# A change to a kernel

A Trainium2 kernel in raw Bass. Each change is traced through the code before it is run; then its result is given, and at the end why.

## The inputs

From the reference program:

~~~python
D_MODEL = 1024
BATCH = 1
SEQ = 512
DEPTH = 1
GLA_HEADS = 4
GLA_DK = 128
GLA_DV = 256
GLA_GATE_RANK = 16
GLA_TAU = 16.0
GLA_CHUNK = 64
NSA_HEADS = 8
NSA_GROUPS = 2
NSA_REP = NSA_HEADS // NSA_GROUPS
NSA_DH = 64
NSA_CMP_LEN = 32
NSA_CMP_STRIDE = 16
NSA_SLC_LEN = 64
NSA_N_SEL = 16
NSA_WINDOW = 512
NSA_Q_BLOCK = 128
D_FF = 2816
RMS_EPS = 1e-6
NEG = -1e30
GLA_QK_W = GLA_HEADS * GLA_DK
GLA_V_W = GLA_HEADS * GLA_DV
NSA_Q_W = NSA_HEADS * NSA_DH
NSA_KV_W = NSA_GROUPS * NSA_DH
NSA_GATE_W = NSA_HEADS * 3
IN_SPLITS = (GLA_QK_W, GLA_QK_W, GLA_V_W, GLA_V_W, GLA_GATE_RANK,
             NSA_Q_W, NSA_KV_W, NSA_KV_W, NSA_KV_W, NSA_KV_W, NSA_KV_W, NSA_KV_W,
             NSA_GATE_W, D_MODEL, D_MODEL)
IN_WIDTH = 4 * GLA_QK_W // 2 + 2 * GLA_V_W + GLA_GATE_RANK + NSA_Q_W + 6 * NSA_KV_W + NSA_GATE_W + 2 * D_MODEL
GRID_W = 64
D_MIX = D_MODEL
D_CONV = D_MIX // 2
D_ATTN = D_MIX - D_CONV
HEAD_DIM = 64
N_HEADS = D_ATTN // HEAD_DIM
CONV_WIDTH = 31
def setup_inputs(seed=0):
    out = dict(first_inputs(seed))
    for name, value in second_inputs(seed + 1).items():
        if name != "x":
            out[name + "_2"] = value
    return out
def setup_inputs(seed=0):
    import zlib
    import numpy as np
    out = dict(_drawn_inputs(seed))
    spreads = {}
    factors = {'nsa_cmp_pe_k': 8.0,
     'norm1_g_2': 8.0,
     'q_norm_g_2': 8.0,
     'k_norm_g_2': 8.0,
     'rpb_2': 8.0,
     'dw_bias_2': 20.001,
     'conv_ln_g_2': 29.197,
     'conv_ln_b_2': 31.276,
     'norm2_g_2': 5.865}
    for name, (base, spread) in spreads.items():
        noise = np.random.default_rng([zlib.crc32(name.encode()), seed]).standard_normal(out[name].shape)
        drawn = base * np.exp(spread * noise) if base else spread * noise
        out[name] = jnp.asarray(drawn.astype(out[name].dtype))
    for name, factor in factors.items():
        out[name] = (out[name] * factor).astype(out[name].dtype)
    return out
~~~

## The kernel

This version passes the check below. Parts that the changes do not touch are left out, as marked.

~~~python
import functools
from contextlib import ExitStack
import numpy as np
import concourse.bass as bass
from concourse import mybir
ALU = mybir.AluOpType
ACT = mybir.ActivationFunctionType
F32 = mybir.dt.float32
F32R = mybir.dt.float32r
I32 = mybir.dt.int32
AX = mybir.AxisListType
P = 128
S = 512
TT = S // P
# ... lines 15 to 23 left out
NH, NG, DH = 8, 2, 64
# ... lines 25 to 29 left out
GW, GR, NAC = 64, 8, 16
NACH = 16
QC = 16
KC = 32
TAPS = 31
HP = TAPS // 2
BM = 2 * KC - QC
KEY_BASE = [min(max(QC * i - NAC // 2, 0), GW - KC) for i in range(4)]
# ... lines 38 to 76 left out
FIRST_SLOT = (8, 13, 18, 23)
STEP_AT = {FIRST_SLOT[s // TT] + s % TT: s for s in range(4 * TT)}
SUMS_AT, SPREAD_AT, VALUES_AT = {6: 0, 11: 1, 16: 2, 19: 3}, {7: 0, 12: 1, 17: 2}, {10: 0, 15: 1, 18: 2}
# ... lines 80 to 85 left out
ONE_BANK = range(10, 13)
# ... lines 87 to 97 left out
CT_COLS = [("ident", P), ("ones", P), ("sel", KD * NACH), ("reset", S), ("causal", P), ("bias0", S), ("bias1", S),
           ("biasc", TT * NG * NCP), ("maskc", TT * NG * NCP)]
CT_AT, _n = {}, 0
for _name, _w in CT_COLS:
    CT_AT[_name] = (_n, _w)
    _n += _w
NCT = _n
def constants():
    c = np.zeros((P, NCT), np.float32)
    def put(name, a):
        at, w = CT_AT[name]
# ... lines 109 to 111 left out
    put("ones", np.ones((P, P)))
    put("sel", np.arange(NACH)[None, None] == 2 * np.arange(KD)[None, :, None] + (p // DH)[:, :, None])
    t = np.arange(S)[None]
    put("reset", np.broadcast_to((t % CH != 0), (P, S)))
# ... lines 116 to 128 left out
def grid_bias(rpb):
    out = np.full((QC, GR, 3, NH, KC, GR), NEG, np.float32)
    for pat, i in enumerate((0, 1, 3)):
        for c in range(QC):
            col = QC * i + c
            first = min(max(col - NAC // 2, 0), GW - NAC)
            k0, b0 = first - KEY_BASE[i], first - col + NAC - 1
            for r in range(GR):
                out[c, r, pat, :, k0:k0 + NAC] = rpb[:, GR - 1 - r:2 * GR - 1 - r, b0:b0 + NAC].transpose(0, 2, 1)
    return out.reshape(P, 3, NH, KC * GR)
def two_blocks_kernel(nc, A):
    with ExitStack() as ctx:
        def sb(name, shape, dt=F32, scope=ctx):
            return scope.enter_context(nc.sbuf_tensor(name, shape, dt))
        sems = {}
        def sem(name):
# ... lines 145 to 150 stand in the diff
        head_roots_ = sb("head_roots", [P, 3, 4 * TT])
        sb("to_a_row", [P, ROW - (FIRST // 4 + NCT + -(-NPV // 8) * 8 + 64) % ROW])
        xT = sb("xT", [P, KD, S])
        raw = sb("raw", [P, 2, CW])
        wH = sb("wH", [P, 2, CW], F32R)
# ... lines 156 to 162 left out
        with ExitStack() as over:
            keys_too = sb("keys_too", [P, S], F32R, over)
        nt_ = sb("nt_", [P, S])
        ssum = sb("ssum", [P, S])
        sc1 = ExitStack()
        with ExitStack() as over:
            sb("under_keys", [P, MISC, S], F32, over)
            keys = sb("keys", [P, KWT + 1 - MISC, S], F32R, over)
# ... lines 171 to 177 left out
        w2k = sb("w2k", [P, DH], F32, sc1)
        w2v = sb("w2v", [P, DH], F32, sc1)
# ... lines 180 to 182 left out
        with ExitStack() as early:
            sb("under_kin", [P, 2, S], F32, early)
            kin = sb("kin", [P, 2, CST, NG, NCMP], F32, early)
            w1k = sb("w1k", [P, CST, DH], F32, early)
            w1v = sb("w1v", [P, CST, DH], F32, early)
# ... lines 188 to 190 left out
        with ExitStack() as gla:
# ... lines 192 to 203 left out
        with ExitStack() as nsa:
# ... lines 205 to 215 left out
        with ExitStack() as mrg:
# ... lines 217 to 225 left out
        with ExitStack() as ffn:
# ... lines 227 to 229 left out
        with ExitStack() as sc2:
            pk = sb("pk", [P, 8, S], F32, sc2)
# ... lines 232 to 234 left out
            bmk = sb("bmk", [P, 3, NH, KC * GR], F32, sc2)
            p2 = sb("p2", [P, 3, 2, GR * KC], F32, sc2)
# ... lines 237 to 244 left out
        def slot_of(kind, n):
            return {"a": 0, "g": 1, "q": 2 + 2 * (n % 2), "k": 3 + 2 * (n % 2), "v": 6 + n % 2}[kind]
        def columns_first(a):
            return a.rearrange("p (c r) -> p r c", r=GR)
        def by_column(a):
            return a.rearrange("p (r c) -> p c r", r=GR)
        def rows_first(a):
            return a.rearrange("p (r c) -> p r c", r=GR)
        B = [ctx.enter_context(nc.psum_tensor(f"bank{i}", [P, S], F32)) for i in range(8)]
# ... lines 254 to 257 left out
        def cst(name):
            at, w = CT_AT[name]
            return ct[:, at:at + w]
        def vec(name, i=0):
            return pv[:, PV_AT[name] + i:PV_AT[name] + i + 1]
        ident, ones = cst("ident"), cst("ones")
# ... lines 264 to 272 left out
        def windows(j):
            at, out = 0, []
            for br, i in WINDOWS[j]:
                out.append((br, i, slice(at, at + (i + 1) * P)))
# ... lines 277 to 284 left out
        def gates_of(r, j):
            (br, i), last = WINDOWS[j][0], WINDOWS[j][-1]
            if len(WINDOWS[j]) == 1:
                return gview_of(r)[:, 1 + br, i:i + 1, :]
            return gview_of(r)[:, 1 + br, i:last[1] + 1:last[1] - i, :] if last[0] == br else gview_of(r)[:, 1 + br:2 + last[0], i, :]
# ... lines 290 to 308 left out
        group_rows = [slice(g * DH, (g + 1) * DH) for g in range(NG)]
# ... lines 310 to 312 left out
        def in1_bank(t):
            return {4: 6, 5: 7, 6: 5, 7: 4}.get(t, t % NBANK)
        def gu1_bank(t):
            return {4: 6, 5: 7, 6: 5, 7: 4}.get(t, (PH["gu1"].t0 + t) % NBANK)
        block = ctx.enter_context(nc.Block())
        @block.sync
        def _(sp):
# ... lines 320 to 327 left out
            for p in PH.values():
                n4 = p.nt // 4
                if p.c0 == 0:
# ... lines 331 to 340 left out
                    sp.dma_start(ct[:, 0:2 * P], A["ct"][:, 0:2 * P]).then_inc(sem("ones_landed"), 16)
# ... lines 342 to 363 left out
        def _(pool):
# ... lines 365 to 409 left out
                    low((m + 2 * h + 1) % 2, m + 2 * h + 2)
                    head_root(h + 1)
            pool.wait_ge(sem("gla_fin"), 2 * GH)
            lows(m + 2 * GH - 1, PH["gu1"].c0 + 2)
            lows(PH["gu1"].c0 + 2, i2 + 2)
# ... lines 415 to 420 stand in the diff
                    pool.wait_ge(sem("conv_add"), u + 1)
                    pool.tensor_tensor(yT[:, 3, :], yT[:, 3, :], tmp[:, u % 2, :], ALU.add)\
                        .then_inc(sem("conv_add"), 1)
            for t in range(1, NT2 + 1):
                low((i2 + t + 1) % 2, i2 + t + 2)
# ... lines 426 to 429 left out
        def _(act):
            act.dma_start(pv[:], A["pv"]).then_inc(sem("pv_landed"), 16)
            act.preload_act_table_set("natural_log_exp_and_others")
            def high(c_slot, landed, used):
# ... lines 434 to 436 left out
                act.activation(wH[:, c_slot, :], raw[:, c_slot, :], ACT.Copy).then_inc(sem("w_hi"), 1)
            def ahead(p, j, it=0, last=False):
                if last and p.c0 + p.nc4 * (p.nt // 4 - 1) + j + 2 >= NCHUNK:
# ... lines 440 to 445 left out
                act.activation(wH[:, s, :], raw[:, s, :], ACT.Copy).then_inc(sem("w_hi"), 1)
            def ahead_beside(p, j, it, per):
# ... lines 448 to 450 left out
                act.activation(wH[:, s, :], raw[:, s, :], ACT.Copy).then_inc(sem("w_hi"), 1)
            def gemm(p, evict=None, mid=None, sums=None):
                def body(it, tiles, base, last=False, mid=None):
                    q = 0
                    for t in range(tiles):
                        while q < p.last_chunk(t):
# ... lines 457 to 459 left out
                            ahead(p, base * p.nc4 // 4 + q, it, last)
# ... lines 461 to 470 left out
                elif p.name == PHASES[-1][0]:
# ... lines 472 to 490 left out
            def high_of_x(use, gain, ready=None, norm=None, beside=False, kts=range(KD)):
                for kt in kts:
                    if ready is not None:
                        act.wait_ge(sem(ready), kt + 1)
                    act.activation(aH[:, kt, :], xT[:, kt, :], ACT.Copy, scale=vec(gain, kt))\
# ... lines 496 to 500 left out
            def load_constants(part):
                a, b = ((2 * P + (NCT - 2 * P) * (part + u) // 3) for u in range(2))
                act.dma_start(ct[:, a:b], A["ct"][:, a:b]).then_inc(sem("ct_landed"), 16)
# ... lines 504 to 507 left out
            def high_of_first(kt):
                act.wait_ge(sem(f"x_landed{kt if kt < 2 else kt // 2 * 2}"), 16)
                act.activation(aH[:, kt, :], xT[:, kt, :], ACT.Copy, scale=vec("g_mix_pre", kt)).then_inc(sem("h1_hi"), 1)
# ... lines 511 to 516 left out
            act.activation(wH[:, 0, 0:HALF], raw[:, 0, 0:HALF], ACT.Copy).then_inc(sem("first_hi"), 1)
# ... lines 518 to 520 left out
            act.activation(wH[:, 0, HALF:CW], raw[:, 0, HALF:CW], ACT.Copy).then_inc(sem("w_hi"), 1)
# ... lines 522 to 544 left out
            for j in range(4):
# ... lines 546 to 548 left out
                if j == 2:
                    act.dma_start(w1k[:], A["w1k"].rearrange("p (l o) -> p l o", o=DH)).then_inc(sem("small_landed"), 16)
                if j == 3:
                    act.dma_start(w1v[:], A["w1v"].rearrange("p (l o) -> p l o", o=DH)).then_inc(sem("small_landed"), 16)
# ... lines 553 to 560 left out
            act.activation(alpha_w[0:ALPHA_ROWS], wa2, ACT.Copy).then_inc(sem("alpha_split"), 1)
            for row in ALPHA_AT[0:2]:
                act.activation(alpha_x[row:row + 32], pj[0:32, MISC, :], ACT.Copy).then_inc(sem("alpha_split"), 1)
# ... lines 564 to 568 left out
            def high_of_keys(br):
                for g, rows in enumerate(group_rows):
                    for half in (rows, group_rows[1 - g]):
                        act.activation(KX[br, g, 0][half], KSRC[br][rows], ACT.Copy).then_inc(sem("keys_hi"), 1)
# ... lines 573 to 600 left out
            def values_of_gla(h):
                act.activation(vS[:], v_by_token[:, :, bass.ds(h * DV, DV)], ACT.Copy).then_inc(sem("gla_vS"), 1)
# ... lines 603 to 646 left out
            def probabilities(r, j):
                k = r * (PER_R - 1) + j - 1
                done = maxima_before(r, j)
                for g in range(NG):
                    for u, (_, _, cols) in enumerate(windows(j)):
# ... lines 652 to 656 left out
            def over_sums(r, j):
                k = r * (PER_R - 1) + j - 1
                act.wait_ge(sem("nsa_gsc"), k + 1)
                for g in range(NG):
                    for u, (_, _, cols) in enumerate(windows(j)):
                        p = pS[:, k % 2, g, cols]
                        act.activation(p, p, ACT.Copy, scale=gsc[:, k % 2, u, g:g + 1]).then_inc(sem("nsa_p"), 1)
            def heads_out(r):
                act.wait_ge(sem("nsa_pv"), (r + 1) * PER_R)
                act.activation(pj[:, NQ + r, :], B[OBANK[r % 2]][:], ACT.Copy).then_inc(sem("nsa_out"), 1)
            for s, (r, j) in enumerate(NSTEPS):
# ... lines 668 to 682 left out
                for n in TANH_AT.get(s, ()):
# ... lines 684 to 690 left out
            for kt in range(KD):
                if kt == OG_ROOM:
                    act.wait_ge(sem("chunk_done"), PH["mgn"].c0 + 2 * KD)
                act.activation(aH[:, kt, :], pj[:, GRR + kt, :], ACT.Copy).then_inc(sem("og_hi"), 1)
# ... lines 695 to 699 left out
            def gate_and_split():
                gate(sgn, 2 * KD)
                act.wait_ge(sem("nsa_out"), NR)
                for kt in range(KD // 2):
                    act.activation(onH[:, kt, :], pj[:, NQ + kt, :], ACT.Copy).then_inc(sem("on_hi"), 1)
            gemm(PH["pg"], mid=(lambda: gate(sg, KD), gate_and_split))
            def high_mix(it, t):
                act.wait_ge(sem("pn_mix"), it * 4 + (t + 1))
                act.activation(aH[:, bass.ds(it * 4 + t, 1), :], B[(PH["pn"].t0 + t) % NBANK][:].unsqueeze(1), ACT.Copy)\
# ... lines 709 to 722 left out
            def swiglu(p, before, norm, by_k=False):
# ... lines 724 to 726 left out
                def high_f(it, j):
                    act.wait_ge(sem("ff_f"), it * 2 + (before + j + 1))
                    act.activation(fH[:, bass.ds(it * 2 + j, 1), :], tmp[:, j, :].unsqueeze(1), ACT.Copy)\
# ... lines 730 to 771 left out
            def gate_of_conv(n):
                act.activation(pk[:, slot_of("g", n), :], pk[:, slot_of("g", n), :], ACT.Sigmoid).then_inc(sem("glu_sig"), 1)
                if n:
                    act.preload_act_table_set("natural_log_exp_and_others")
            def square_of_head(kind, pp):
# ... lines 777 to 780 left out
                act.activation(sq[:, "qk".index(kind), :], pk[:, slot_of(kind, pp), :], ACT.Square).then_inc(sem("qk_sq"), 1)
            def head_roots(pp):
# ... lines 783 to 785 left out
                act.activation(hroot, B[6][:, 0:4 * TT], ACT.Ln, scale=1.0 / DH, bias=vec("eps")).then_inc(sem("qk_ln"), 1)
                act.wait_ge(sem("qk_ln"), pp + 1)
                act.activation(hroot, hroot, ACT.Exp, scale=-0.5).then_inc(sem("qk_exp"), 1)
            def head_roots_wide(pp):
                act.wait_ge(sem("qk_root"), pp + 1)
                for of in range(2):
                    act.activation(hwide[:, of].rearrange("p t (h d) -> p t h d", h=2),
# ... lines 793 to 798 stand in the diff
                    act.activation(p2[:, s % 3, hf, :], p2[:, s % 3, hf, :], ACT.Exp, scale=-1.0, bias=nm2[:, s, hf:hf + 1],
                                   accum_out=rs2[:, s, hf:hf + 1]).then_inc(sem("na_exp"), 1)
            def over_sums(s):
                act.wait_ge(sem("na_rec"), s + 1)
                for hf in range(2):
                    act.activation(p2[:, s % 3, hf, :], p2[:, s % 3, hf, :], ACT.Copy, scale=rs2[:, s, hf:hf + 1])\
                        .then_inc(sem("na_p"), 1)
            def values(pp, half):
# ... lines 807 to 809 left out
                act.activation(VS[:, pp % 2, 2 * half:2 * half + 2],
                               B[6 if pp < 3 else 4][:].rearrange("p (i v d) -> p i v d", i=2, v=2), ACT.Copy).then_inc(sem("na_VS"), 1)
            def taps(u0, n):
                for u in range(u0, u0 + n):
                    act.wait_ge(sem("conv_add"), u)
                    act.activation(tmp[:, u % 2, :], up[:, 3, u:u + S], ACT.Copy, scale=pv[:, w + u:w + u + 1])\
                        .then_inc(sem("conv_mul"), 1)
            def conv_out(n):
# ... lines 818 to 820 left out
                act.activation(yT[:, TAP_CHANNELS[n], :], B[7][:], ACT.Copy).then_inc(sem("conv_out"), 1)
            def high_out(pp):
                act.wait_ge(sem("na_pv"), TT * (pp + 1))
                act.activation(rows_first(mH[:, pp, :]), columns_first(B[5][:]), ACT.Copy).then_inc(sem("na_hi"), 1)
            rsqrt(5, B[6][:], D, (sem("sum_ready"), 5), nr[:], B[5][:])
            act.preload_act_table_set("sigmoid_and_others")
            for t in range(1, NT2):
# ... lines 828 to 830 left out
                if t in SPREAD_AT:
                    head_roots_wide(SPREAD_AT[t])
# ... lines 833 to 849 left out
                if t in STEP_AT:
                    probabilities(STEP_AT[t])
                if t == 4:
                    act.wait_ge(sem("conv_in"), 2)
                    act.activation(yT[:, 3, :], up[:, 3, 0:S], ACT.Identity, scale=pv[:, w:w + 1], bias=vec("dw_bias", 3))\
                        .then_inc(sem("conv_mul"), 1)
                if 4 <= t < 4 + TAPS // 2:
                    taps(2 * t - 7, 2)
                if t in STEP_AT:
# ... lines 859 to 864 stand in the diff
                square(n5 + j, lambda: yT[:, j, :], wait=(sem("ln_cen"), j + 1))
                if j == 1:
                    head_roots_wide(3)
            ahead(p, NT2 - 1)
            q = PH["out2"]
            rsqrt(6, narrow(B[7]), S, (sem("sum_ready"), 7), root)
            act.preload_act_table_set("exp_and_others")
            def tanh_of_conv(j):
                act.wait_ge(sem("conv_x"), j + 1)
                act.activation(sq[:, j % 2, :], yT[:, j, :], ACT.Tanh, scale=0.5).then_inc(sem("conv_tanh"), 1)
            def high_of_conv(j):
                act.wait_ge(sem("conv_silu"), j + 1)
# ... lines 877 to 885 stand in the diff
            values(3, 0)
            ahead(q, 0)
            tanh_of_conv(2)
            probabilities(12)
            high_of_conv(2)
# ... lines 891 to 906 left out
            def square_and_high(t):
# ... lines 908 to 910 left out
                act.activation(aH[:, (t + 4) % KD, :], xT[:, t, :], ACT.Copy, scale=vec("g_norm2", t)).then_inc(sem("h4_hi"), 1)
# ... lines 912 to 925 left out
        def _(pe):
            def tile_products(p, it, base, tiles, H, L, first=None, mid=None, turn=0, after=None, order=None, alone=None, idle=False):
                for t in range(tiles):
# ... lines 929 to 933 left out
                    for k in range(p.k):
# ... lines 935 to 942 left out
                        block_ = slice(b * P, (b + 1) * P) if order is None else slice(order[k] * P, (order[k] + 1) * P)
# ... lines 944 to 975 left out
            def token_sums(out, src, start, stop):
                for t in range(TT):
                    mm = pe.matmul(out[:, t:t + 1], src[:, t * P:(t + 1) * P], ones[:, 0:1], start=start and t == 0, stop=stop,
                                   skip_group_check=True)
                return mm
            def total_with_last(used, bank):
                pe.wait_ge(sem("sq_used"), used - 1)
                token_sums(bank, ssum, True, False).then_inc(sem("sq_used"), 1)
                pe.wait_ge(sem("sq_ready"), used)
# ... lines 985 to 991 stand in the diff
                    mm = pe.transpose(bank[:, t * P:(t + 1) * P], root[:, t:t + 1].to_broadcast([P, P]), ident)
                mm.then_inc(sem("root_spread"), 1)
            def total(used, bank):
                pe.wait_ge(sem("sq_used"), used)
                pe.matmul(bank[:], ones, ssum[:], start=True, stop=True).then_inc(sem("sum_ready"), 1)
            pe.wait_ge(sem("zeros"), 1)
            for _ in range(2):
                mm = pe.matmul(B[7][:], tmp[:, 0, 0:P], tmp[:, 0, :], start=True, stop=True, skip_group_check=True)
# ... lines 1000 to 1004 left out
            for k in range(KD):
                s = k // 2 % 2
                blocks_ = [slice((k % 2 * 4 + t) * P, (k % 2 * 4 + t + 1) * P) for t in range(4)]
# ... lines 1008 to 1042 left out
            def values_by_token(g, ks=range(KD)):
                for k in ks:
                    q = p.c0 + 4 * g + k // 2
                    s, cols = q % 2, slice(k % 2 * S, (k % 2 + 1) * S)
                    if k % 2 == 0:
                        pe.wait_ge(sem("w_lo"), q + 1)
                    for t in range(TT):
                        if k == 0:
                            pe.wait_ge(sem("bank_free"), p.t0 + 4 * g + t + 1)
                        bank, tokens = B[(p.t0 + 4 * g + t) % NBANK], slice(t * P, (t + 1) * P)
# ... lines 1053 to 1061 left out
            def hidden_of_blocks(i, w1):
                for b in range(CST):
                    for g, rows in enumerate(group_rows):
                        mm = pe.matmul(B[7][rows, i * 64:i * 64 + NCMP], w1[:, b, :], kin[:, i, b, g, :],
# ... lines 1066 to 1080 left out
            for g in range(NG):
                r = slice(g * DH, (g + 1) * DH)
                pe.matmul(B[6][r, 0:NCMP], w2k[r, :], hid[r, 0, :], start=True, stop=True)
                mm = pe.matmul(B[(7, 5)[g]][0:NCMP, 0:DH], hid[r, 1, :], w2v[r, :], start=True, stop=True)
# ... lines 1085 to 1090 left out
            def head_of_gla(h, ago):
# ... lines 1092 to 1101 left out
                for t in range(TT):
                    c = slice(t * P, (t + 1) * P)
# ... lines 1104 to 1117 left out
                for e in range(2):
                    ec = slice(e * P, (e + 1) * P)
                    for t in range(TT):
                        c = slice(t * P, (t + 1) * P)
                        mm = pe.matmul(B[e][:, c], vS[:, t, ec], attnT[:, t, :], start=True, stop=(t == 0),
                                       skip_group_check=True)
                        if t:
                            mm = pe.matmul(B[e][:, c], st[:, t - 1, ec], qw[:, (t - 1) * P:t * P], start=False, stop=True,
                                           skip_group_check=True)
# ... lines 1127 to 1129 left out
                pe.matmul(B[6][:], ones, sq[:, 0, :], start=True, stop=True).then_inc(sem("gla_ms"), 1)
# ... lines 1131 to 1134 left out
            rows = [slice(g * DH, (g + 1) * DH) for g in range(NG)]
# ... lines 1136 to 1142 left out
            def scores(s, r, j):
                if j == 0:
                    pe.wait_ge(sem("nsa_qlo"), (r + 1) * NG)
                if s == 0:
                    pe.wait_ge(sem("keys_c"), 8)
                    pe.wait_ge(sem("keys_lo"), 8)
                if r + j:
                    pe.wait_ge(sem("nsa_max"), maxima_before(r, j))
                if j == 0:
                    for g in range(NG):
                        for i in range(TT):
                            mm = pe.matmul(B[SBANK[g]][:, i * 2 * NCP:(i + 1) * 2 * NCP], qst[:, r % 2, g, i * P:(i + 1) * P],
                                           kcx[:, g, :], start=True, stop=True)
                        mm.then_inc(sem("nsa_s"), 1)
                    return
                for g in range(NG):
                    for br, i, cols in windows(j):
                        for part in range(2):
                            mm = pe.matmul(B[SBANK[g]][:, cols], qst[:, r % 2, g, i * P:(i + 1) * P],
                                           KX[br, g, part][:, 0:(i + 1) * P], start=(part == 0), stop=(part == 1))
                    mm.then_inc(sem("nsa_s"), 1)
# ... lines 1164 to 1180 left out
            def values(r, j):
                out = B[OBANK[r % 2]]
                pe.wait_ge(sem("nsa_pTS"), r * T_OF_R + 1 + j * NG)
                if j == 0:
                    if r >= 2:
                        pe.wait_ge(sem("nsa_out"), r - 1)
                    pe.matmul(out[:], vcS[:], pT[0:NG * NCP, 0, :], start=True, stop=False,
                              skip_group_check=True).then_inc(sem("nsa_pv"), 1)
                    return
                for n, (br, i, kt) in enumerate(key_blocks(j)):
                    for g in range(NG):
                        mm = pe.matmul(out[rows[g], i * P:(i + 1) * P], vv[br][:, kt, rows[g]], pT[:, g, n * P:(n + 1) * P],
                                       start=False, stop=(br == 1 and kt == i), skip_group_check=True)
                mm.then_inc(sem("nsa_pv"), 1)
            pe.wait_ge(sem("bank_free"), NBANK + PH["mgn"].t0)
            for s in range(len(NSTEPS) + 2):
                if s == 0:
                    pe.wait_ge(sem("gla_raw"), GH)
                    scores(0, 0, 0)
                    gate_products(M_UNITS[0])
                elif s < len(NSTEPS):
                    scores(s, *NSTEPS[s])
# ... lines 1203 to 1205 left out
                elif s == len(NSTEPS):
# ... lines 1207 to 1222 left out
            for k in range(KD):
# ... lines 1224 to 1226 left out
                blocks_ = [slice((k % 2 * 4 + t) * P, (k % 2 * 4 + t + 1) * P) for t in range(4)]
# ... lines 1228 to 1251 left out
            def add_up(k):
                pe.wait_ge(sem("sq_ready"), 4 * KD + k + 1)
                pe.matmul(B[6][:], ones, sq[:, k % 2, :], start=(k == 0), stop=(k == KD - 1),
                          skip_group_check=True).then_inc(sem("sq_used" if k < KD - 1 else "sum_ready"), 1)
            def block_product(bank, s, b, H, L, start, stop):
                hi, lo = wH[:, s, b * P:(b + 1) * P], wL[:, s, b * P:(b + 1) * P]
                pe.matmul(bank[:], hi, H, start=start, stop=False, skip_group_check=True)
                pe.matmul(bank[:], hi, L, start=False, stop=False, skip_group_check=True)
                return pe.matmul(bank[:], lo, H, start=False, stop=stop, skip_group_check=True)
            def head_sums(pp):
# ... lines 1262 to 1264 left out
                for of in range(2):
                    for t in range(TT):
                        c = 2 * (of * TT + t)
                        mm = pe.matmul(B[6][:, c:c + 2], sq[:, of, t * P:(t + 1) * P], cst("sel")[:, 0:2], start=True, stop=True,
                                       skip_group_check=True)
                mm.then_inc(sem("qk_sum"), 1)
            def head_spread(pp, of):
# ... lines 1272 to 1275 left out
                else:
                    pe.wait_ge(sem("qk_normed"), 2 * pp + 1)
# ... lines 1278 to 1282 left out
            def value_turns(pp, half):
                bank = B[6 if pp < 3 else 4]
                if half == 0:
                    pe.wait_ge(sem("bank_free"), NBANK + PH["in2"].t0 + IN2.index(("v", pp)) + 1)
                    pe.wait_ge(sem("qk_normed"), 2 * (pp + 1))
                    if pp == 3:
                        pe.wait_ge(sem("na_pTS"), 12)
                else:
                    pe.wait_ge(sem("na_VS"), 2 * pp + 1)
                for i in (2 * half, 2 * half + 1):
                    for v in range(2):
                        k0 = KEY_BASE[i] * GR + v * P
                        mm = pe.transpose(bank[:, (i % 2 * 2 + v) * P:(i % 2 * 2 + v + 1) * P],
# ... lines 1296 to 1314 stand in the diff
                if s >= 10:
                    pe.wait_ge(sem("qk_normed"), min(s - 3, 8))
                if s >= 12:
                    pe.wait_ge(sem("na_VS"), 8)
                for hf in range(2):
                    for v in range(2):
                        n = 2 * hf + v
                        mm = pe.transpose(B[4][:, n * P:(n + 1) * P], p2[:, s % 3, hf, v * P:(v + 1) * P], ident)
                mm.then_inc(sem("na_pT"), 1)
            def values(s):
# ... lines 1325 to 1329 left out
                for v in range(2):
                    for hf in range(2):
                        n = 2 * hf + v
                        mm = pe.matmul(B[5][heads[hf], i * P:(i + 1) * P], VS[:, pp % 2, i, v, heads[hf]],
                                       pT2[:, s % 3, n * P:(n + 1) * P], start=(v == 0), stop=(v == 1), skip_group_check=True)
# ... lines 1335 to 1339 left out
            for k in range(KD):
                b = slice(k * P, (k + 1) * P)
                pe.wait_ge(sem("h3_hi"), k + 1)
                pe.matmul(bank0[:], wH[:, s0, b], aH[:, k, :], start=(k == 0), stop=False, skip_group_check=True)
                pe.matmul(bank0[:], wL[:, s0, b], aH[:, k, :], start=False, stop=False, skip_group_check=True)
                add_up(k)
            def low_products(ks):
                for k in ks:
                    pe.wait_ge(sem("h3_lo"), k + 1)
                    mm = pe.matmul(bank0[:], wH[:, s0, k * P:(k + 1) * P], aL[:, k, :], start=False, stop=(k == KD - 1), skip_group_check=True)
                return mm
            def high_products(k):
                b = slice(k * P, (k + 1) * P)
                pe.matmul(bank1[:], wH[:, s1, b], aH[:, k, :], start=(k == 0), stop=False, skip_group_check=True)
                pe.matmul(bank1[:], wL[:, s1, b], aH[:, k, :], start=False, stop=False, skip_group_check=True)
# ... lines 1355 to 1360 left out
            for k in range(KD):
                if k >= 2:
                    high_products(k)
                mm = pe.matmul(bank1[:], wH[:, s1, k * P:(k + 1) * P], aL[:, k, :], start=False, stop=(k == KD - 1), skip_group_check=True)
            mm.then_inc(sem("chunk_done"), 1)
            for t in range(2, NT2):
# ... lines 1367 to 1369 left out
                for k in range(KD):
                    if k == 1:
                        if t in STEP_AT:
                            scores(STEP_AT[t])
                        if t - 3 in STEP_AT:
                            values(STEP_AT[t - 3])
# ... lines 1376 to 1379 left out
                    if k == 4 and t == NT2 - 1:
                        pe.wait_ge(sem("ln_add"), 3)
                        pe.wait_ge(sem("conv_out"), 3)
                        pe.matmul(B[7][:], ones, ssum[:], start=True, stop=True).then_inc(sem("sum_ready"), 1)
                    if k == 2 and t in SPREAD_AT:
                        head_spread(SPREAD_AT[t], 0)
                    if k == 3 and t - 1 in STEP_AT:
                        turned(STEP_AT[t - 1])
                    if k == (4 if SUMS_AT.get(t) else 6) and t in SUMS_AT:
                        head_sums(SUMS_AT[t])
                    if k == 5 and t in SPREAD_AT:
                        head_spread(SPREAD_AT[t], 1)
# ... lines 1392 to 1395 left out
            for n, (t, k) in enumerate(OUT2):
                slot, b = NT2 + n // 4, n % 4
                if b == 2 and slot - 2 in STEP_AT and slot < 28:
                    values(STEP_AT[slot - 2])
                if b == 2 and slot - 1 in STEP_AT:
                    turned(STEP_AT[slot - 1])
                if slot == 28 and b == 0:
                    values(15)
                if slot in (20, 21) and b == 3:
                    head_spread(3, slot - 20)
                if slot == 20 and b == 2:
                    pe.wait_ge(sem("sq_used"), 5 * KD + 4)
                    token_sums(B[7], ssum, True, True).then_inc(sem("sum_ready"), 1)
                if slot == 20 and b == 3:
                    spread_root(3, B[7])
                if slot == 22 and b == 3:
                    value_turns(3, 0)
                if slot == 23 and b == 2:
# ... lines 1414 to 1416 left out
                if t not in seen:
# ... lines 1418 to 1428 left out
                    if t == 5:
                        pe.wait_ge(sem("conv_val"), 4)
# ... lines 1431 to 1433 left out
                        pe.wait_ge(sem("na_lo"), 4)
                if k < 4:
                    pe.wait_ge(sem("conv_lo"), k + 1)
                else:
                    pe.wait_ge(sem("na_lo"), k - 3)
                H, L = (aH[:, k, :], aL[:, k, :]) if k < 4 else (mH[:, k - 4, :], mL[:, k - 4, :])
# ... lines 1440 to 1455 stand in the diff
                elif n in OUT2_ALONE:
                    mm.then_inc(sem("out2_tile"), 1)
                elif (t, k) == (7, 3):
                    mm.then_inc(sem("out2_conv"), 1)
            gemm(PH["gu2"], first="h4_lo", mid=lambda: total(5 * KD + 4 + KD, B[4]), turn=4)
            gemm(PH["dn2"], fH, fL, first=("ff_fL", KF + 2))
        @block.vector
        def _(dve):
# ... lines 1464 to 1506 left out
            def evict(p, write, first=0, last=None):
                with dve.Fori(first, p.nt // 4 if last is None else last) as it:
# ... lines 1509 to 1511 left out
            def normed_to(dst):
                def write(it, t, bank):
                    dve.tensor_tensor(dst[:, bass.ds(it * 4 + t, 1), :], bank[:].unsqueeze(1), nr[:].unsqueeze(1), ALU.mult)\
                        .then_inc(sem("bank_free"), 1)
                return write
            def copy_and_square(p, dst, u):
                def write(it, t, bank):
                    dve.wait_ge(sem("sq_ready"), it * 4 + (u * KD + t + 1))
                    dve.tensor_scalar(dst[:, bass.ds(it * 4 + t, 1), :], bank[:].unsqueeze(1), 1.0, None, ALU.mult)\
# ... lines 1521 to 1552 left out
            def group(g, tiles=4, first=0):
                for t in range(4 * g + first, 4 * g + first + tiles):
                    dve.wait_ge(sem("chunk_done"), p.c0 + t + 1)
                    slot = t + IN1_FIRST if t < IN1_EARLY else t - IN1_EARLY
                    dve.tensor_tensor(pj[:, slot, :], B[(p.t0 + t) % NBANK][:], nr[:], ALU.mult)\
# ... lines 1558 to 1562 left out
            for i, (tile, pe_name) in enumerate(((KCT, "pe_k"), (VCT, "pe_v"))):
                for a in range(CL // CST):
                    for g, rows in enumerate(group_rows):
                        src = pj[rows, tile, a * CST:a * CST + NCMP * CST].rearrange("p (n b) -> p b n", b=CST)
                        pos = pv[rows, PV_AT[pe_name] + a * CST:PV_AT[pe_name] + (a + 1) * CST].unsqueeze(2)\
                            .to_broadcast([DH, CST, NCMP])
# ... lines 1569 to 1589 left out
            def log_gate(h):
# ... lines 1591 to 1593 left out
                link(dve.tensor_tensor_scan(bT[:, h, :], cst("reset"), bT[:, h, :], 0.0, ALU.mult, ALU.add))
                link(dve.tensor_copy(lasts[:, h, :], bT[:, h, CH - 1::CH]))
                first_halves = bT[:, h, :].rearrange("p (n two c) -> p n two c", two=2, c=CH)[:, :, 0, :]
                dve.tensor_tensor(first_halves, first_halves, lasts[:, h, 0::2].unsqueeze(2).to_broadcast([P, TT, CH]), ALU.subtract)\
# ... lines 1598 to 1602 left out
            def low_of_keys(br):
                for g in (1, 0):
                    rows, other = group_rows[g], group_rows[1 - g]
# ... lines 1606 to 1608 left out
                    for half in (other, rows):
                        dve.tensor_tensor(KX[br, g, 1][half], KSRC[br][rows], KX[br, g, 0][rows].bitcast(F32), ALU.subtract)\
# ... lines 1611 to 1622 left out
            for g, rows in enumerate(group_rows):
                for half in (rows, group_rows[1 - g]):
                    dve.tensor_copy(kcx[half, g, 0:NCP], kcT[rows, :]).then_inc(sem("keys_c"), 1)
# ... lines 1626 to 1637 left out
            def keys_of_gla(h, heads_decayed):
# ... lines 1639 to 1642 left out
                dve.tensor_tensor(tiles_(kd[:, 0:S - P]), tiles_(ke[:, 0:S - P]),
                                  decays(h, 1)[:, 0:TT - 1].to_broadcast([P, TT - 1, P]), ALU.mult).then_inc(sem("gla_qk"), 1)
# ... lines 1645 to 1648 left out
            def queries_of_state(h):
                dve.wait_ge(sem("gla_qk"), h * 4 + 3)
                dve.tensor_tensor(tiles_(qw[:, 0:S - P]), tiles_(qe[:, P:S]),
                                  decays(h, 0)[:, 1:TT].to_broadcast([P, TT - 1, P]), ALU.mult).then_inc(sem("gla_qk"), 1)
# ... lines 1653 to 1666 left out
            def low_of_queries(r):
                for g, rows in enumerate(group_rows):
                    dve.wait_ge(sem("nsa_qhi"), r * NG + g + 1)
                    dve.scalar_tensor_tensor(qst[group_rows[1 - g], r % 2, g, :], pj[rows, NQ + r, :], DH ** -0.5 * 2.0 ** r,
                                             qst[rows, r % 2, g, :].bitcast(F32), ALU.mult, ALU.subtract).then_inc(sem("nsa_qlo"), 1)
            def head_of_gla(h, more):
# ... lines 1673 to 1699 left out
                dve.tensor_scalar(pj[:, bass.ds(h + GK, 1), :], B[1][:].unsqueeze(1), vec("gla_g", 1), None, ALU.mult).then_inc(sem("gla_raw"), 1)
# ... lines 1701 to 1713 left out
            dve.tensor_tensor(gcmp, gcmp, maskc[:, :, :, 0:1].to_broadcast([P, TT, NG, NR]), ALU.mult).then_inc(sem("gates_valid"), 1)
# ... lines 1715 to 1876 left out
            def out_of_psum(t):
# ... lines 1878 to 1884 left out
                if n >= 2:
                    if kind == "v":
                        dve.wait_ge(sem("na_VT"), 2 * (n - 1))
                    else:
                        dve.wait_ge(sem("na_s"), 2 * TT * (n - 1))
                dve.tensor_tensor(dst.rearrange("p (c r) -> p c r", r=GR), by_column(bank),
                                  nrc[:].rearrange("p (c r) -> p c r", r=GR), ALU.mult).then_inc(sem("bank_free"), 1)
            def gated(n):
                dve.wait_ge(sem("glu_sig"), (0, 3, 1, 2).index(n) + 1)
                if n == 0:
                    dve.wait_ge(sem("up_zero"), 2)
                dve.tensor_tensor(up[:, n, HP:HP + S], pk[:, 0, :], pk[:, 1, :], ALU.mult).then_inc(sem("conv_in"), 1)
# ... lines 1897 to 1912 left out
            def masked_max(s):
# ... lines 1914 to 1918 left out
                for hf in range(2):
                    one = s in ONE_BANK
                    dve.wait_ge(sem("na_s"), 2 * s + 2 if one else 2 * s + hf + 1)
                    second = 7 if s >= ONE_BANK.stop else 3
# ... lines 1923 to 1942 left out
            def normed(pp, of):
                dve.wait_ge(sem("qk_spread"), 2 * pp + of + 1)
                a = pk[:, slot_of("qk"[of], pp), :]
                dve.scalar_tensor_tensor(a, a, vec(("qn_g", "kn_g")[of]), B[6 if pp < 3 else 4][:], ALU.mult, ALU.mult)\
                    .then_inc(sem("qk_normed"), 1)
# ... lines 1948 to 2011 left out
            def scaled(j):
                dve.scalar_tensor_tensor(yT[:, j, :], yT[:, j, :], vec("ln_g", j), B[7][:], ALU.mult, ALU.mult)\
                    .then_inc(sem("conv_val"), 1)
                dve.wait_ge(sem("conv_val"), j + 1)
# ... lines 2016 to 2097 left out
    at = np.cumsum([0, GH * DK, GH * DK, GH * DV, GH * DV, RANK, NH * DH] + 6 * [NG * DH] + [gw, D, D])
# ... lines 2099 to 2112 left out
        at = t * D
# ... lines 2114 to 2156 left out
~~~

## The check

Each version is built for the chip and then run in the instruction-level simulator with its race detector on. The run must end, and the outputs must be finite and agree with the reference within bounds. A version can fail by a data race, a semaphore race, a deadlock, NaN or inf, wrong values, a read of memory that it has not written, or a refusal by the build. The simulator fills memory that was never written with NaN and refuses most reads of bytes that still belong to an earlier tile.

## Change 1, to the kernel above

~~~diff
--- before.py
+++ after.py
@@ -145,6 +145,9 @@
             if name not in sems:
                 sems[name] = ctx.enter_context(nc.semaphore(name))
             return sems[name]
+        with ExitStack() as over:
+            sb("under_bias", [P, CT_AT["reset"][0]], F32, over)
+            qz = sb("qz", [P, 2, 2, S], F32, over)
         ct = sb("ct", [P, NCT])
         pv = sb("pv", [P, NPV])
         roots = sb("roots", [P, 3, TT])
@@ -415,6 +418,10 @@
             pool.wait_ge(sem("ffn1_done"), 1)
             pool.memset(up_[:, :, 0:HP], 0.0).then_inc(sem("up_zero"), 1)
             pool.memset(up_[:, :, HP + S:], 0.0).then_inc(sem("up_zero"), 1)
+            pool.wait_ge(sem("up_zero"), 2)
+            for hf, other in enumerate((slice(DH, P), slice(0, DH))):
+                pool.memset(qz[other, :, hf, :], 0.0).then_inc(sem("qz_zero"), 1)
+            pool.wait_ge(sem("qz_zero"), 2)
             def add_taps(t, n):
                 for u in range(t, t + n):
                     pool.wait_ge(sem("conv_mul"), u + 1)
@@ -793,6 +800,12 @@
                                    hroot[:, 2 * TT * of:2 * TT * (of + 1)].rearrange("p (t h) -> p t h", h=2).unsqueeze(3)
                                    .to_broadcast([P, TT, 2, DH]),
                                    ACT.Copy, scale=(DH ** -0.5, 1.0)[of]).then_inc(sem("qk_wide"), 1)
+            def queries_of_head(pp, hf):
+                rows = slice(hf * DH, (hf + 1) * DH)
+                act.wait_ge(sem("qk_normed"), 2 * pp + 1)
+                if pp >= 2:
+                    act.wait_ge(sem("na_s"), 2 * TT * (pp - 1))
+                act.activation(qz[rows, pp % 2, hf, :], pk[rows, slot_of("q", pp), :], ACT.Copy).then_inc(sem("na_q"), 1)
             def probabilities(s):
                 for hf in range(2):
                     act.wait_ge(sem("na_max"), 2 * s + hf + 1)
@@ -859,6 +872,9 @@
                     over_sums(STEP_AT[t])
                 if t in SUMS_AT:
                     head_roots(SUMS_AT[t])
+                if t in SPREAD_AT:
+                    for hf in range(2):
+                        queries_of_head(SPREAD_AT[t], hf)
             n5 = 5 * KD
             act.wait_ge(sem("qk_sum"), 4)
             for j in range(4):
@@ -877,9 +893,11 @@
                 act.activation(aH[:, j, :], yT[:, j, :], ACT.Copy, scale=0.5).then_inc(sem("conv_hi"), 1)
             probabilities(10)
             over_sums(10)
+            queries_of_head(3, 0)
             tanh_of_conv(0)
             probabilities(11)
             high_of_conv(0)
+            queries_of_head(3, 1)
             over_sums(11)
             tanh_of_conv(1)
             high_of_conv(1)
@@ -985,7 +1003,7 @@
                 token_sums(bank, sq[:, (used - 1) % 2, :], False, True).then_inc(sem("sum_ready"), 1)
             def idle_products(n):
                 for _ in range(n):
-                    pe.matmul(B[7][:], ones, ct[:, 0:S], start=True, stop=True, skip_group_check=True)
+                    pe.matmul(B[7][:].rearrange("p (t c) -> p t c", t=TT), ones, ones.unsqueeze(1).to_broadcast([P, TT, P]), start=True, stop=True, skip_group_check=True)
             def spread_root(n, bank):
                 pe.wait_ge(sem("root_ready"), n)
                 for t in range(TT):
@@ -1296,19 +1314,19 @@
                                           pk[:, slot_of("v", pp), k0:k0 + P], ident)
                 mm.then_inc(sem("na_VT"), 1)
             heads = [slice(hf * DH, (hf + 1) * DH) for hf in range(2)]
-            def scores(s, between=None, second=3):
+            def scores(s, second=3):
                 pp, i = s // TT, s % TT
+                if s == 0:
+                    pe.wait_ge(sem("qz_zero"), 2)
                 if i == 0:
+                    pe.wait_ge(sem("na_q"), 2 * (pp + 1))
                     pe.wait_ge(sem("qk_normed"), 2 * (pp + 1))
                 pe.wait_ge(sem("na_max"), 2 * s)
                 for hf in range(2):
-                    out = B[2][:, hf * GR * KC:(hf + 1) * GR * KC] if between else B[(2, second)[hf]][:, 0:GR * KC]
-                    pe.matmul(out, pk[heads[hf], slot_of("q", pp), i * P:(i + 1) * P],
-                              pk[heads[hf], slot_of("k", pp), KEY_BASE[i] * GR:(KEY_BASE[i] + KC) * GR],
+                    out = B[2][:, hf * GR * KC:(hf + 1) * GR * KC] if s in ONE_BANK else B[(2, second)[hf]][:, 0:GR * KC]
+                    pe.matmul(out, qz[:, pp % 2, hf, i * P:(i + 1) * P],
+                              pk[:, slot_of("k", pp), KEY_BASE[i] * GR:(KEY_BASE[i] + KC) * GR],
                               start=True, stop=True, skip_group_check=True).then_inc(sem("na_s"), 1)
-                    if between and hf == 0:
-                        between()
-                        pe.wait_ge(sem("na_s"), 2 * s + 1)
             def turned(s):
                 pe.wait_ge(sem("na_p"), 2 * s + 2)
                 pe.wait_ge(sem("na_pTS"), s)
@@ -1440,16 +1458,11 @@
                 def product():
                     return block_product(B[OUT2_BANK[t]], (p.c0 + n // CB) % 2, n % CB, H, L, t not in seen, OUT2[n + 1:].count((t, k)) == 0 and
                                          all(o[0] != t for o in OUT2[n + 1:]))
-                if b == 0 and STEP_AT.get(slot, 0) >= ONE_BANK.stop:
-                    pe.wait_ge(sem("conv_val"), 4)
+                if b == 0 and slot in STEP_AT:
+                    if STEP_AT[slot] >= ONE_BANK.stop:
+                        pe.wait_ge(sem("conv_val"), 4)
                     scores(STEP_AT[slot], second=7)
-                    mm = product()
-                elif b == 0 and slot in STEP_AT:
-                    last = []
-                    scores(STEP_AT[slot], lambda: last.append(product()))
-                    mm = last[0]
-                else:
-                    mm = product()
+                mm = product()
                 seen.add(t)
                 if n % CB == CB - 1:
                     mm.then_inc(sem("chunk_done"), 1)
~~~

### Trace

**Step 1. The hunks.**
1. Allocation: a pad `under_bias` of `CT_AT["reset"][0]` columns and `qz` [128,2,2,512] F32, in a scope closed before `ct` is allocated.
2. Pool: waits `up_zero` 2, two memsets of `qz`, semaphore `qz_zero`.
3. ACT: `queries_of_head`, copying half of `pk` slot q into `qz`; waits `qk_normed`, `na_s`; increments `na_q`.
4. ACT tile loop: calls at t in `SPREAD_AT`.
5. ACT out2 part: calls for pp=3, one before `tanh_of_conv(0)`, one after `high_of_conv(0)`.
6. PE `idle_products`: moving operand becomes `ones` broadcast, bank 7.
7. PE `scores`: 128-row contraction from `qz` and the whole k tile; `between` gone; `ONE_BANK` selects bank 2 halves.
8. PE out2 loop: scores, then one product.

**Step 2. Where does `qz` lie?** `ident` 128, `ones` 128, `sel` KD*NACH = 8*16 = 128, so `reset` starts at column 384. `qz` takes 2*2*512 = 2048 columns: 384 to 2431 of `ct`. The columns after 384 are reset 512 (to 896), causal 128 (1024), bias0 (1536), bias1 (2048), biasc and maskc. NCMP is (512-32)/16+1 = 31, and NCP holds at least that, so each of the last two is at least 4*2*31 = 248 and NCT is at least 2544. The overlay therefore stays inside `ct`, and no space is added. Closing a scope and allocating over it is also how `keys_too` and `keys` are placed.

**Step 3. Are those columns dead when overwritten?** Printed readers are `cst("reset")` in `log_gate` and `maskc` for `gates_valid`, both in the first block. In the second block `ident`, `ones` and `cst("sel")[:, 0:2]` are read, below column 384. The one straddling reader was `ct[:, 0:S]`, reaching columns 384 to 511; hunk 6 removes it. Pool writes after `pool.wait_ge(sem("ffn1_done"), 1)`. The first block's FFN consumes the mixer's outputs, which consumed these constants. The line that increments `ffn1_done` is left out, so the final link rests on its name and on its guarding `up`. ACT's writes come later still, behind `qk_normed`, a second-block value.

**Step 4. Is the new idle product legal?** Output `B[7][:].rearrange("p (t c) -> p t c", t=TT)` is [128,4,128], one 2 KiB bank. The moving operand is `ones` with a zero step, count 4, then 128: 512 columns, partitions in dim 0. The code already feeds a broadcast to `pe.transpose`. `ones` lands with the first `ct` DMA, covering columns 0 to 255, so less must have arrived than for the former operand.

**Step 5. Zeros and copies.** For hf=0, `other` is 64:128; for hf=1 it is 0:64; both buffers are covered. ACT writes `rows`, 0:64 for hf=0 and 64:128 for hf=1: exactly the complement, so Pool and ACT never share bytes. Every byte has a writer before PE reads: `pe.wait_ge(sem("qz_zero"), 2)` at s=0 for the zeros, `na_q` for the data. Only Pool increments `qz_zero`, and only to 2; PE's wait and Pool's own wait both need both. Pool's added `up_zero` wait is met by its two preceding memsets.

The ACT copy stays within its own partitions, F32 to F32.

**Step 6. Counts over pp.**
- pp=0, t=7: waits `qk_normed` 1, writes buffer 0, `na_q` 2. `scores(0)` at slot 8 waits `na_q` 2.
- pp=1, t=12: `qk_normed` 3, buffer 1, `na_q` 4; `scores(4)` at slot 13.
- pp=2, t=17: waits `na_s` 8, the count after steps 0 to 3 (two each), the readers of buffer 0. Those were slots 8 to 11.
- pp=3: `na_s` 16, after steps 4 to 7; `scores(12)` at slot 23 waits `na_q` 8.

Could DVE overwrite a q slot while ACT still copies it? `out_of_psum` for n≥2 waits `na_s` 2*TT*(n-1), 8 for n=2; those scores waited for `na_q` 2, so the copies had finished. The order is carried through.

**Step 7. Does ACT block the tile loop?** At t=7 ACT waits for `normed(0, 0)`. PE issues `head_spread(0, 0)` at k=2 of that tile, using `hwide`, which ACT filled earlier in t=7. `head_spread(0, 1)` at k=5 waits `qk_normed` 1, so DVE had to do the q norm before tile 7 could finish. Slots 7, 12 and 17 are not in `STEP_AT`, so no probabilities or sums of the same slot stand behind. At t=12 `turned(3)` needs `na_p` 8, given by ACT at t=11.

**Step 8. Does ACT block out2?** `queries_of_head(3, 0)` waits `qk_normed` 7. That needs `head_spread(3, 0)` at slot 20, b=3. Before it PE does `scores(10)`, `values(8)`, `turned(9)` and `token_sums`, all fed by ACT work issued earlier. `rsqrt(6, ...)` also precedes. The suspicion is that DVE awaits `conv_tanh` before `normed(3, 0)`, since `tanh_of_conv(0)` now stands behind the wait. `spread_root(3, B[7])`, on which `scaled` reads bank 7, follows `head_spread(3, 0)` on PE, so the reverse DVE order would be odd; but DVE's lines 2016 to 2097 and the `OUT2` table are left out. This stays open, with no printed line supporting the cycle.

The second call adds no new `qk_normed` count. It precedes `over_sums(11)`, needed by `turned(11)` at slot 22; `turned(10)` at slot 21 already waits `min(7, 8)` = 7. So it blocks nothing new.

**Step 9. The scores.** Contraction over 128 rows: the wrong head's q rows are zero, its k rows are finite after `normed`, and `qk_normed` 2*(pp+1) still guards k. The sum equals the 64-row one. Shapes: stationary [128,128], moving 256 columns, output [128,256].

The removed `between` separated two products of row tiles 0:64 and 64:128 into bank 2. The Trainium skill's PSUM page says writes from different row tiles of one tiling mode into one bank and quadrant at the same time collide. Both products now span all rows, and the TensorE page has matmuls start and end in program order, so the separation has no object. hf=1's `start=True` clears bits of the bank, not hf=0's data, and nothing accumulates onto it. DVE waits `2 * s + 2` for steps in `ONE_BANK`, so it does not read during the second write.

**Step 10. The out2 loop.** Slots 20, 21 and 23 are steps 10, 11 and 12, all in `ONE_BANK`: bank 2, `second=7` ignored. Steps from 13 keep the `conv_val` 4 wait before bank 7. In the tile loop, steps 0 to 9 keep banks 2 and 3. `product()` runs once per n before `seen.add(t)`, so its start flag is unchanged.

**Step 11. Weighing.** No printed line gives a fault. The residual risks are the hidden DVE order in step 8 (a deadlock) and the chain behind `ffn1_done`. The riskiest new access is Pool's zeroing of `ct` bytes, closed by the `ffn1_done` wait together with the new `idle_products` operand. The forecast is that the version passes.

Verdict before the run: it passes the check (chance of passing: 83 in 100).

### Result

The version passed the check.

## Why change 1 passed

A near version failed with a data race:

~~~text
RaceCondition: Serialization hazard (Pool instruction with Q7 core 4 writing SBUF partitions 64-79 then Pool instruction with Q7 core 0 writing SBUF partitions 64-79): the earlier instruction is Pool instruction #182 and engine Pool is only synchronized with Pool instructions through #179 when the current instruction issues; two Q7 cores both reading, or both writing, the same 16 SBUF partitions at the same time can corrupt data and hang the Pool engine (seen on trn2 hardware). Make the Pool engine wait for the earlier instruction's completion before it issues the current one.
Earlier instruction:
[cut]
~~~

From that version to this one:

~~~diff
--- before.py
+++ after.py
@@ -419,6 +419,8 @@
             pool.memset(up_[:, :, 0:HP], 0.0).then_inc(sem("up_zero"), 1)
             pool.memset(up_[:, :, HP + S:], 0.0).then_inc(sem("up_zero"), 1)
+            pool.wait_ge(sem("up_zero"), 2)
             for hf, other in enumerate((slice(DH, P), slice(0, DH))):
                 pool.memset(qz[other, :, hf, :], 0.0).then_inc(sem("qz_zero"), 1)
+            pool.wait_ge(sem("qz_zero"), 2)
             def add_taps(t, n):
                 for u in range(t, t + n):
~~~

The easiest place to break is the new pair of Pool memsets. The hazard rule comes from the message: two Q7 cores both writing the same 16 partitions at once can corrupt data and hang the engine. Cores are counted from an operand's start partition. `up_[:, :, HP + S:]` takes all partitions, so its core 4 writes 64-79. The first new memset, hf=0, has `other` 64:128, so its core 0 writes 64-79. That the bytes differ does not help. The near version lacked `pool.wait_ge(sem("up_zero"), 2)`, and its message names core 4 and then core 0 on 64-79. The later instruction starts at 64 and the kernel before the change passes, so it is this `qz` memset, the only added Pool instruction that starts there; the earlier one, #182, is likely the second `up_` memset. Program order does not help; the Trainium skill's GPSIMD engine page says consecutive Pool instructions are no barrier between cores.

The second missing line, `pool.wait_ge(sem("qz_zero"), 2)`, guards the reverse: core 0 on 64-79, then core 4 of a later full-width instruction. That half alone was not run. The second `qz` memset starts at 0, where cores 0 to 3 match the full-width map, and shares no partitions with the first.

On a chip. No chip run of this version is shown, and a pass in the simulator leaves that open.

The trace in hindsight. Steps 6, 7, 9 and 10 carry the forecast: their counts of `na_q`, `qk_normed` and `na_s`, and the slots, recount correctly. The forecast was reached without the hazard that the near run shows. Step 5 checked that the added `up_zero` wait "is met by its two preceding memsets", and that Pool and ACT share no bytes, but did not ask which Q7 cores touch partitions 64-79 in neighbouring Pool instructions. Step 11 accordingly named `ffn1_done` and the `idle_products` operand as the closing lines, missing the two new waits.

Step 8 rested on left-out DVE lines and the `OUT2` table; the run ended, so no deadlock there in the simulator. Step 3 relied on the unseen increment of `ffn1_done`; no race was reported.

To carry over. When a change adds a Pool instruction that starts at partition 64 beside full-width ones, map each one's Q7 cores from its own start partition, and look for a completion wait before it and after it even when the bytes are disjoint.
